# A change to a kernel

A Trainium2 kernel in raw Bass. Each change is traced through the code before it is run; then its result is given, and at the end why.

## The inputs

From the reference program:

~~~python
D_MODEL = 1024
BATCH = 1
SEQ = 1024
DEPTH = 1
DEC_BATCH = 8
DEC_SEQ = 1
PAST_LEN = 1024
PAGE_SIZE = 128
NSA_HEADS = 8
NSA_KV_HEADS = 2
HEAD_DIM = 64
NSA_GROUP = NSA_HEADS // NSA_KV_HEADS
NSA_WIDTH = NSA_HEADS * HEAD_DIM
KV_WIDTH = NSA_KV_HEADS * HEAD_DIM
CMP_BLOCK = 32
SLC_BLOCK = 64
SLC_TOPN = 16
WINDOW = 512
QUERY_BLOCK = 128
ATTN_SCALE = HEAD_DIM ** -0.5
RET_HEADS = 8
RET_KDIM = 64
RET_VDIM = 64
RET_WIDTH = RET_HEADS * RET_VDIM
RET_CHUNK = 128
ROPE_BASE = 10000.0
REL_BUCKETS = 32
REL_MAX_DIST = 1024
EPS = 1e-6
MIX_WIDTH = NSA_WIDTH + RET_WIDTH
SPLIT_WIDTHS = (NSA_WIDTH, KV_WIDTH, KV_WIDTH, KV_WIDTH, KV_WIDTH, KV_WIDTH, KV_WIDTH,
                3 * NSA_HEADS, NSA_WIDTH, RET_HEADS * RET_KDIM, RET_HEADS * RET_KDIM, RET_WIDTH, RET_WIDTH)
IN_WIDTH = sum(SPLIT_WIDTHS)
SPLIT_POINTS = tuple(int(v) for v in np.cumsum(SPLIT_WIDTHS)[:-1])
kernel_name = 'hybrid_nsa_retention_step'
_drawn_inputs = setup_inputs
def setup_inputs(seed: int = 0) -> dict:
    key = jax.random.key(seed)
    ks = jax.random.split(key, 24)
    n_pages = PAST_LEN // PAGE_SIZE
    n_phys = (DEC_BATCH * n_pages * 5) // 4
    win_buf = min(WINDOW, PAST_LEN)
    nrm = lambda k, shape, scale: jax.random.normal(k, shape, jnp.float32) * scale
    pool = (n_phys, PAGE_SIZE, NSA_KV_HEADS, HEAD_DIM)
    flat_in = CMP_BLOCK * HEAD_DIM
    return {
        'x_prompt': nrm(ks[0], (BATCH, SEQ, D_MODEL), 1.0),
        'x_sample': nrm(ks[1], (DEC_BATCH, DEC_SEQ, D_MODEL), 1.0),
        'cache_cmp_k': nrm(ks[2], pool, 1.0),
        'cache_cmp_v': nrm(ks[3], pool, 1.0),
        'cache_slc_k': nrm(ks[4], pool, 1.0),
        'cache_slc_v': nrm(ks[5], pool, 1.0),
        'cache_win_k': nrm(ks[6], (DEC_BATCH, win_buf, NSA_KV_HEADS, HEAD_DIM), 1.0),
        'cache_win_v': nrm(ks[7], (DEC_BATCH, win_buf, NSA_KV_HEADS, HEAD_DIM), 1.0),
        'state_ret': nrm(ks[8], (DEC_BATCH, RET_HEADS, RET_KDIM, RET_VDIM), 1.0),
        'page_table': jax.random.permutation(ks[9], n_phys)[:DEC_BATCH * n_pages].reshape(DEC_BATCH, n_pages).astype(jnp.int32),
        'norm_g': 1.0 + nrm(ks[10], (D_MODEL,), 0.02),
        'w_in': nrm(ks[11], (D_MODEL, IN_WIDTH), D_MODEL ** -0.5),
        'q_norm_g': 1.0 + nrm(ks[12], (HEAD_DIM,), 0.02),
        'k_norm_g': 1.0 + nrm(ks[13], (HEAD_DIM,), 0.02),
        'cmp_pe_k': nrm(ks[14], (CMP_BLOCK, HEAD_DIM), 0.1),
        'cmp_w1_k': nrm(ks[15], (flat_in, HEAD_DIM), flat_in ** -0.5),
        'cmp_w2_k': nrm(ks[16], (HEAD_DIM, HEAD_DIM), HEAD_DIM ** -0.5),
        'cmp_pe_v': nrm(ks[17], (CMP_BLOCK, HEAD_DIM), 0.1),
        'cmp_w1_v': nrm(ks[18], (flat_in, HEAD_DIM), flat_in ** -0.5),
        'cmp_w2_v': nrm(ks[19], (HEAD_DIM, HEAD_DIM), HEAD_DIM ** -0.5),
        'rel_bias': nrm(ks[20], (REL_BUCKETS, NSA_HEADS), 0.5),
        'ret_gn_g': 1.0 + nrm(ks[21], (RET_WIDTH,), 0.02),
        'w_out': nrm(ks[22], (MIX_WIDTH, D_MODEL), MIX_WIDTH ** -0.5),
    }
def setup_inputs(seed=0):
    import zlib
    import numpy as np
    out = dict(_drawn_inputs(seed))
    spreads = {}
    factors = {'cache_slc_k': 6.616,
     'cache_slc_v': 5.36,
     'q_norm_g': 8.0,
     'k_norm_g': 2.808,
     'cmp_pe_k': 8.0,
     'cmp_pe_v': 6.726,
     'rel_bias': 2.704,
     'ret_gn_g': 7.542}
    for name, (base, spread) in spreads.items():
        noise = np.random.default_rng([zlib.crc32(name.encode()), seed]).standard_normal(out[name].shape)
        drawn = base * np.exp(spread * noise) if base else spread * noise
        out[name] = jnp.asarray(drawn.astype(out[name].dtype))
    for name, factor in factors.items():
        out[name] = (out[name] * factor).astype(out[name].dtype)
    return out
~~~

## The kernel

This version passes the check below. Parts that the changes do not touch are left out, as marked.

~~~python
import math
from contextlib import ExitStack
import numpy as np
import concourse.bass as bass
from concourse import mybir
from concourse.alu_op_type import AluOpType as ALU
ACT = mybir.ActivationFunctionType
AX = mybir.AxisListType.X
F32 = mybir.dt.float32
F32R = mybir.dt.float32r
I32 = mybir.dt.int32
P = 128
# ... lines 13 to 16 left out
B = 8
# ... lines 18 to 85 left out
def layout(nc, s):
    m = Memory(nc, 16512)
    s.ident = m.put("ident", [P, P])
# ... lines 89 to 123 left out
    s.raw_a = Memory(nc, s.w_region).put("raw_pages_a", [P, FIRST, PAGES, P])
    s.c_first = [nc.alloc_semaphore(name=f"c_first{u}") for u in range(FIRST)]
def normalise_x(nc, s, io):
# ... lines 127 to 134 left out
    with ExitStack() as ctx:
# ... lines 136 to 139 left out
        norm_ready, turned, high_ready, low_ready = (
            sem("norm_ready"), sem("turned"), sem("high_ready"), sem("low_ready"))
# ... lines 142 to 146 left out
        def _(sp):
            for t in range(NT):
                if t >= XS:
                    sp.wait_ge(turned, 2 * (t - XS + 1))
# ... lines 151 to 166 left out
        def _(pool):
            nc.gpsimd.memset(relx[32:33, :], MASK).then_inc(mask_set, 1)
            pool.wait_ge(mask_set, 1)
            nc.gpsimd.memset(s.ident[:], 0.0).then_inc(ident_ready, 1)
            pool.wait_ge(ident_ready, 1)
            nc.gpsimd.affine_select(out=s.ident[:], in_=s.ident[:], compare_op=ALU.not_equal, fill=1.0, base=0,
# ... lines 173 to 180 left out
        def _(act):
# ... lines 182 to 190 left out
            def high(t):
                n = rows_of(t)
                for half in range(2):
                    i = 2 * t + half
                    act.wait_ge(turned, i + 1)
# ... lines 196 to 246 left out
        def _(pe):
            pe.wait_ge(ident_ready, 2)
            for t in range(NT):
                n = rows_of(t)
                pe.wait_ge(norm_ready, t + 1)
                for half in range(2):
# ... lines 253 to 255 left out
                    for j in range(4):
                        k = 4 * half + j
                        last = nc.tensor.transpose(s.ps[:, i % 4, P * j:P * j + n],
                                                   xt[0:n, t % XS, P * k:P * k + P], s.ident[0:n, 0:n])
                    last.then_inc(turned, 1)
# ... lines 261 to 274 left out
def project(nc, s, io):
# ... lines 276 to 302 left out
    with ExitStack() as ctx:
# ... lines 304 to 326 left out
        def _(sp):
# ... lines 328 to 344 left out
            for g in range(NG):
                if g + 1 < NG:
                    load_w(g + 1)
                for t in range(NT):
# ... lines 349 to 372 left out
                    if kind == "zn" and t < 2 * FIRST:
# ... lines 374 to 404 left out
        def _(pool):
# ... lines 406 to 409 left out
            def root(i, n, width, mean, done):
                pool.wait_ge(mean, i + 1)
                nc.gpsimd.tensor_tensor(s.stat[0:n, 8:8 + width], s.stat[0:n, 8:8 + width],
                                        view(s.small[0:n, S_HALF:S_HALF + 1], [0, width]), ALU.pow).then_inc(done, 1)
# ... lines 414 to 713 left out
        def _(pe):
# ... lines 715 to 735 left out
            def turn_ret(t):
# ... lines 737 to 741 left out
                for bank, src in ((3, s.qr), (4, s.kr)):
                    for j in range(4):
                        last = nc.tensor.transpose(s.ps[:, bank, P * j:P * j + P], src[:, t, P * j:P * j + P], s.ident[:])
# ... lines 745 to 759 left out
                if c >= 1:
                    pe.wait_ge(r_state, c)
                    pe.wait_ge(cen_ready, c)
                for h in range(H):
                    out = s.ps[:, 7, HD * h:HD * h + HD]
                    nc.tensor.matmul(out, scd[:, h, :], vr[:, c % 2, HD * h:HD * h + HD], start=True, stop=False)
                    last = nc.tensor.matmul(out, qdt[:, h // 2, :], state[:, h, :], start=False, stop=True)
                last.then_inc(r_out, 1)
                pe.wait_ge(r_kd, c + 1)
                if c + 1 < TT:
                    pe.wait_ge(r_qdt, c + 2)
                for j in range(4):
                    last = nc.tensor.matmul(s.ps[:, 3, P * j:P * j + P], kd[:, P * j:P * j + P], vr[:, c % 2, P * j:P * j + P],
                                            start=True, stop=True)
                last.then_inc(r_grown, 1)
            def post(i):
                kind, t = kind_of(i), i % NT
                n = rows_of(t)
                st = s.st[0:n, i % 2, :]
                one = s.ident[0:n, 0:n]
                pe.wait_ge(k_norm, norm_index(kind, t) + 1)
                low_before = {"q": 2 * t, "wg": 2 * NT + t, "kv": 3 * NT + t}[kind]
                if low_before:
                    pe.wait_ge(k_low, low_before)
                def doubled(bank, at, src):
                    return nc.tensor.transpose(s.ps[:, bank, at:at + P], src, one)
                if kind == "wg":
                    if t < TT:
                        for h in range(HKV):
                            last = doubled(3, P * h, s.sq[:, 256 + P * h:256 + P * h + P])
                    else:
                        last = nc.tensor.transpose(s.ps[:, 3, 0:B], st[:, 0:KVW], one)
                    last.then_inc(k_turned, 1)
                if kind == "kv":
                    for j in range(2):
                        last = nc.tensor.transpose(s.ps[:, 3, P * j:P * j + n], st[:, KVW * j:KVW * j + KVW], one)
                    last.then_inc(k_turned, 1)
                    if t < TT:
                        for h in range(HKV):
                            last = doubled(4, P * h, s.sq[:, 256 + P * h:256 + P * h + P])
                    else:
                        last = nc.tensor.transpose(s.ps[:, 4, 0:B], st[:, 2 * KVW:3 * KVW], one)
                    last.then_inc(k_turned, 1)
                if kind == "q":
                    if t < TT:
                        for half in range(2):
                            for j in range(4):
                                last = doubled(3 + half, P * j, qd[:, i % 2, P * (4 * half + j):P * (4 * half + j) + P])
                            last.then_inc(k_turned, 1)
                    else:
                        for j in range(G):
                            last = nc.tensor.transpose(s.ps[:, 3, B * j:B * j + B], qd[0:n, i % 2, P * j:P * j + P], one)
                            if j % 2:
                                last.then_inc(k_turned, 1)
            for i in range(n_idx):
                kind, t = kind_of(i), i % NT
                if kind == "vr" and t < TT:
                    turn_ret(t)
                proj(i)
                if kind == "vr":
                    if t < TT:
                        score(t)
                    if t >= 1:
                        out_ret(t - 1)
                if i >= 1 and post_evac_kind(i - 1):
                    post(i - 1)
def retention_norm(nc, s, dve, own, cen, n, bank, out_sem, out_value, free_sem, free_value, cen_ready, gn_sq, gn_mean):
    heads = lambda ap: view(ap, [HD, H], [1, HD])
    dve.wait_ge(out_sem, out_value)
    if free_value >= 1:
        dve.wait_ge(free_sem, free_value)
    own.step(nc.vector.tensor_reduce(s.stat[0:n, 0:H], heads(bank[0:n]), AX, ALU.add))
    own.sync()
    own.step(nc.vector.tensor_scalar(s.stat[0:n, 16:24], s.stat[0:n, 0:H], 1.0 / HD, None, ALU.mult))
    own.sync()
    nc.vector.tensor_tensor(heads(cen[0:n, 0:1]), heads(bank[0:n]), view(s.stat[0:n, 16:17], [1, H], [0, HD]),
                            ALU.subtract).then_inc(cen_ready, 1)
    dve.wait_ge(gn_sq, out_value)
    own.step(nc.vector.tensor_reduce(s.stat[0:n, 0:H], heads(s.sq[0:n, 0:1]), AX, ALU.add))
    own.sync()
# ... lines 840 to 846 stand in the diff
    s.ck_l = m.put("ck_low", [P, HKV, NBP], F32R)
    s.cv_bd = m.put("cv_blocks", [P, HKV, G, HD])
    s.cks = m.put("ck_sample", [P, NBS])
    s.cvs = m.put("cv_sample", [P, 2, KVW])
    s.d_region = m.at
    s.short = Memory(nc, s.rq_region + 4 * H * T).put("bias_short", [P, H, 2 * NBP])
    m.at = s.x_region
    s.raw_at = m.at
    s.raw = m.put("w_out_raw", [P, KT, 512])
    s.kraw = m.put("keys_raw", [P, 2, PAGES + 4, P])
    s.after_kraw = m.at
    s.w_first = [nc.alloc_semaphore(name=f"o_w_in{k}") for k in range(KT)]
    s.k_first = [nc.alloc_semaphore(name=f"d_keys_first{b}") for b in range(2)]
def compress(nc, s, io):
    m = Memory(nc, s.x_region)
    w1 = m.put("w1_blocks", [P, 2, CB, P])
    raw_b = m.put("raw_pages_b", [P, SLOTS - FIRST, PAGES, P])
    w2 = m.put("w2_blocks", [P, 2, P])
    hid = m.put("hidden", [P, 2, NBS + NBP])
    sq = m.put("c_squares", [P, 3, KVW])
    nat = m.put("ck_natural", [P, 2, KVW])
    dup = m.put("ck_doubled", [P, HKV, 2, HD])
    stat = m.put("c_stats", [P, 32])
    assert m.at <= s.w_region
    kcs = Memory(nc, s.w_region + 4 * FIRST * PAGES * P).put("kcs", [P, CB, NBS + NBP])
    assert s.w_region + 4 * FIRST * PAGES * P + 4 * CB * (NBS + NBP) <= SB_END
    raw = lambda u: s.raw_a[:, u % SLOTS, :, :] if u % SLOTS < FIRST else raw_b[:, u % SLOTS - FIRST, :, :]
    pool_dram = [c.rearrange("n t h d -> n t (h d)") for c in (io["cache_cmp_k"], io["cache_cmp_v"])]
    with ExitStack() as ctx:
        sem = s.semaphore
        raw_in = [sem(f"c_raw_in{b}") for b in range(SLOTS)]
        raw_in_pool = [sem(f"c_raw_in_pool{b}") for b in range(SLOTS)]
        w1_in, w2_in, zeroed = [sem(f"c_w1_in{kv}") for kv in range(2)], sem("c_w2_in"), sem("c_zeroed")
        cleared = sem("c_cleared")
        short_set, short_in, prompt_kept = sem("c_short_set"), sem("c_short_in"), sem("c_prompt_kept")
        turned, evacuated, first_out, silu_out = sem("c_turned"), sem("c_evacuated"), sem("c_first_out"), sem("c_silu")
        second_out, squared, meaned, rooted = sem("c_second_out"), sem("c_squared"), sem("c_meaned"), sem("c_rooted")
        normed, key_turned, key_high, blocks_set = sem("c_normed"), sem("c_key_turned"), sem("c_key_high"), sem("c_blocks_set")
        v_steps, a_steps = sem("c_v_steps"), sem("c_a_steps")
        block = ctx.enter_context(nc.Block())
        OUT_BANK = [6, 7, 3]
        KEYS = 4
        tiles = [(P * j, P) for j in range(2)] + [(NBS, NBP)]
        w1_dram, w2_dram = (io["cmp_w1_k"], io["cmp_w1_v"]), (io["cmp_w2_k"], io["cmp_w2_v"])
        def load_pages(engine, u, some, loaded):
            kv, b = u // B, u % B
            if u >= SLOTS:
                engine.wait_ge(turned, 2 * (u - SLOTS + 1))
            for p in some:
                page = engine.value_load(s.pages[0:1, PAGES * b + p:PAGES * b + p + 1], min_val=0, max_val=N_PHYS - 1)
                engine.dma_start(raw(u)[:, p, :], pool_dram[kv][bass.ds(page, 1), :, :].rearrange("a t c -> (a t) c")).then_inc(loaded[u % SLOTS], 16)
        def load_w1(engine, kv, half):
            at = slice(HD * half, HD * half + HD)
            engine.dma_start(w1[at, kv, :, HD * half:HD * half + HD],
# ... lines 901 to 911 stand in the diff
                    at = slice(HD * half, HD * half + HD)
                    sp.dma_start(w2[at, kv, HD * half:HD * half + HD], w2_dram[kv]).then_inc(w2_in, 16)
            for u in range(SLOTS, 2 * B):
                load_pages(sp, u, SP_PAGES, raw_in)
            for a in range(P // CB):
                sp.dma_start(s.short[CB * a:CB * a + CB, :, 0:NBP], dram(io["table"], O_BLK + 3 - a, [35, CB], [L_TABLE, H], [1, NBP])).then_inc(short_in, 16)
            sp.wait_ge(short_in, 16 * (P // CB))
        @block.gpsimd
        def _(pool):
            for u in range(FIRST, SLOTS):
                load_pages(pool, u, POOL_PAGES, raw_in_pool)
            nc.gpsimd.memset(w2[:], 0.0).then_inc(zeroed, 1)
            pool.wait_ge(zeroed, 1)
            for half in range(2):
                at, off = slice(HD * half, HD * half + HD), HD * (1 - half)
                nc.gpsimd.memset(w1[at, 1, :, off:off + HD], 0.0).then_inc(zeroed, 1)
                pool.wait_ge(zeroed, 2 + half)
            nc.gpsimd.memset(s.short[:, :, NBP:2 * NBP], MASK).then_inc(short_set, 1)
            for u in range(SLOTS, 2 * B):
                load_pages(pool, u, POOL_PAGES, raw_in_pool)
            pool.wait_ge(short_set, 1)
            pool.wait_ge(prompt_kept, 2)
            nc.gpsimd.memset(s.cv_bd[:], 0.0).then_inc(blocks_set, 1)
            pool.wait_ge(blocks_set, 1)
            for j, (_, n) in enumerate(tiles):
                pool.wait_ge(meaned, j + 1)
                nc.gpsimd.tensor_tensor(stat[0:n, 8 * j + 4:8 * j + 6], stat[0:n, 8 * j + 4:8 * j + 6],
                                        view(s.small[0:n, S_HALF:S_HALF + 1], [0, 2]), ALU.pow).then_inc(rooted, 1)
                pool.wait_ge(rooted, j + 1)
# ... lines 941 to 951 stand in the diff
                act.wait_ge(first_out, 2 * kv + 2)
                nc.scalar.activation(hid[:, kv, :], s.ps[:, 4 + kv, 0:NBS + NBP], ACT.Silu).then_inc(silu_out, 1)
                if kv == 1:
                    act.wait_ge(key_turned, 1)
                    nc.scalar.activation(s.ck_h[:], view(s.ps[:, KEYS, 2 * P:2 * P + 1], [P, HKV], [1, NBP]), ACT.Copy).then_inc(key_high, 1)
                for j, (_, n) in enumerate(tiles):
                    act.wait_ge(second_out, 3 * kv + j + 1)
                    if kv == 0:
                        nc.scalar.activation(sq[0:n, j, :], s.ps[0:n, OUT_BANK[j], 0:KVW], ACT.Square).then_inc(squared, 1)
                    elif j < 2:
                        own.step(nc.scalar.activation(s.cvs[:, j, :], s.ps[:, OUT_BANK[j], 0:KVW], ACT.Copy))
                    else:
                        act.wait_ge(blocks_set, 1)
                        for g in range(G):
                            for h in range(HKV):
                                own.step(nc.scalar.activation(s.cv_bd[NBP * g:NBP * g + NBP, h, g, :],
                                                              s.ps[0:NBP, OUT_BANK[2], HD * h:HD * h + HD], ACT.Copy))
            own.sync()
        @block.vector
        def _(dve):
            own = Chain(dve, v_steps)
            def keep_prompt(kv):
                nc.vector.tensor_copy(kcs[:, :, NBS:NBS + NBP], s.kct[:, kv, :].rearrange("p (i n) -> p i n", i=CB)).then_inc(prompt_kept, 1)
            def evacuate(u):
                kv, b = u // B, u % B
                if kv == 1 and b % 4 == 0:
                    dve.wait_ge(first_out, b // 4 + 1)
                for half in range(2):
                    i = 2 * u + half
                    dve.wait_ge(turned, i + 1)
                    nc.vector.tensor_tensor(view(kcs[:, 0, NBP * b + 16 * half:NBP * b + 16 * half + 1], [1, 16], [NBS + NBP, CB]),
                                            view(s.ps[:, i % 3, 0:1], [CB, 16], [1, CB]),
                                            view(s.pet[:, kv, 0:1], [0, 16], [1, CB]), ALU.add).then_inc(evacuated, 1)
            def key_means():
                for j, (_, n) in enumerate(tiles):
                    dve.wait_ge(squared, j + 1)
                    own.step(nc.vector.tensor_reduce(stat[0:n, 8 * j:8 * j + 2], view(sq[0:n, j, 0:1], [HD, 2], [1, HD]), AX, ALU.add))
                    own.sync()
                    nc.vector.tensor_scalar(stat[0:n, 8 * j + 4:8 * j + 6], stat[0:n, 8 * j:8 * j + 2], 1.0 / HD, EPS, ALU.mult, ALU.add).then_inc(meaned, 1)
            def key_norms():
                for j, (_, n) in enumerate(tiles):
                    bank = s.ps[0:n, OUT_BANK[j], :]
                    dve.wait_ge(rooted, j + 1)
                    for h in range(HKV):
                        src, scale = bank[:, HD * h:HD * h + HD], stat[0:n, 8 * j + 4 + h:8 * j + 5 + h]
                        if j < 2:
                            own.step(nc.vector.scalar_tensor_tensor(nat[0:n, j, HD * h:HD * h + HD], src, scale, s.kgain[0:n, :], ALU.mult, ALU.mult))
                        else:
                            own.step(nc.vector.scalar_tensor_tensor(dup[0:n, h, :, :], view(src, [0, 2], [1, HD]), scale,
                                                                    view(s.kgain[0:n, :], [0, 2], [1, HD]), ALU.mult, ALU.mult))
                own.sync()
                dve.sem_inc(normed, 1)
            for half in range(2):
                at, off = slice(HD * half, HD * half + HD), HD * (1 - half)
                nc.vector.memset(w1[at, 0, :, off:off + HD], 0.0).then_inc(cleared, 1)
            for u in range(2 * B):
                if u % B == 4:
                    keep_prompt(u // B)
                evacuate(u)
                if u == B + 5:
                    key_means()
            key_norms()
            dve.wait_ge(key_high, 1)
            own.step(nc.vector.tensor_copy(s.cks[:], s.ps[:, KEYS, 0:2 * P]))
            own.step(nc.vector.tensor_tensor(s.ck_l[:], view(s.ps[:, KEYS, 2 * P:2 * P + 1], [P, HKV], [1, NBP]), f32(s.ck_h[:]), ALU.subtract))
# ... lines 1017 to 1037 stand in the diff
                    if kv == 0:
                        pe.wait_ge(cleared, 2)
                    else:
                        pe.wait_ge(zeroed, 3)
                else:
# ... lines 1043 to 1048 stand in the diff
                if kv == 0:
                    pe.wait_ge(w2_in, 64)
                else:
                    pe.wait_ge(normed, 1)
                pe.wait_ge(silu_out, kv + 1)
                for j, (c0, n) in enumerate(tiles):
                    nc.tensor.matmul(s.ps[0:n, OUT_BANK[j], 0:KVW], hid[:, kv, c0:c0 + n], w2[:, kv, :], start=True, stop=True).then_inc(second_out, 1)
            def turn_keys():
                pe.wait_ge(normed, 1)
                for j in range(2):
                    nc.tensor.transpose(s.ps[:, KEYS, P * j:P * j + P], nat[:, j, :], s.ident[:])
                for h in range(HKV):
# ... lines 1061 to 1071 stand in the diff
            second(1)
R_ = B * H
def attend_prompt(nc, s, io):
    RP, BANKS = 3, (4, 5, 7)
    m = Memory(nc, s.x_region)
    lf = m.put("full_logits", [P, H, T])
    full = m.put("bias_full", [P, H, T])
    short = s.short
    lw = m.put("window_logits", [P, H, WIN + P])
    lc = m.put("block_logits", [P, H * NBP])
    pt = m.put("weights_turned", [P, RP, HKV, 512])
    ptc = m.put("block_weights", [P, H * NBP])
    ot = m.put("out_turned", [P, 2, 512])
    part = m.put("branch_out", [P, 2, 512])
    yt = m.put("y_tile", [P, 2, 512])
    zt = m.put("z_tile", [P, 2, 512])
    st = m.put("a_stats", [P, 128])
    one = m.put("ident_rounded", [P, P], F32R)
    edge = m.put("edge_mask", [P, P])
    edge_r = m.put("edge_mask_rounded", [P, P], F32R)
    assert m.at <= SB_END, m.at
    units, groups, items, due = [], [], [], []
    for t in range(TT):
        for br in ("f", "w"):
            n = t + 1 if br == "f" else min(t, WIN // P) + 1
            gi = len(groups)
            if br == "f":
                units.append((t, "c", 0, 2))
                due.append(len(items))
            before = len(items)
            if gi:
                items += [(gi - 1, b) for b in range(groups[gi - 1][3])]
                if groups[gi - 1][1] == "f":
                    items.append((gi - 1, "c"))
            fresh = len(items) - before
            first_unit = len(units)
            units += [(t, br, h, n) for h in range(H)]
            due += [before + -(-fresh * max(0, j - 1) // (H - 2)) for j in range(H)]
            groups.append((t, br, first_unit, n))
    n_u, n_g = len(units), len(groups)
    items += [(n_g - 1, b) for b in range(groups[-1][3])]
    n_k = len(items)
    due += [n_k]
    items_to = [max(k for k, it in enumerate(items) if it[0] == gi and it[1] != "c") + 1 for gi in range(n_g)]
    c_item = [next(k for k, it in enumerate(items) if it == (2 * t, "c")) for t in range(TT)]
    out_of = lambda k: items[k][0] if 0 <= k < n_k and items[k][1] != "c" and k + 1 == items_to[items[k][0]] else None
    LW, LO, LB, LS = 2, 2, 4, 5
    HALF = T // 2
    NEAR = T - 2 * P
    S_MIN, S_C, S_SUMS, S_SCALE, S_SUM = 0, 16, 48, 64, 80
    tail = LS + 1
    ring = []
    for k in range(n_k + tail):
        if k < n_k:
            ring += [((k, "c"), False)] if items[k][1] == "c" else [((k, 0), True), ((k, 1), False)]
        if 0 <= k - LW < n_k and items[k - LW][1] == "c":
            ring.append(((k - LW, "sum"), False))
        if out_of(k - LB) is not None:
            ring.append(((k - LB, "out"), False))
    turn_of = {key: r for r, (key, _) in enumerate(ring)}
    taken_by = lambda r: sum(1 for q in range(r + 1) if ring[q][1] == ring[r][1])
    last_of = lambda gi: items_to[gi] - 1
    bank = lambda *key: s.ps[:, BANKS[turn_of[key] % 3], :]
    turned_to = lambda *key: sum(1 for q in range(turn_of[key] + 1) if ring[q][0][1] != "sum")
    with ExitStack() as ctx:
        sem = s.semaphore
        near_in, middle_in, far_in, edge_set, edge_kept = sem("near_in"), sem("middle_in"), sem("far_in"), sem("edge_set"), sem("edge_kept")
        z_in = [sem(f"z_in{b}") for b in range(2)]
        scored, biased, exped, c_ready = sem("scored"), sem("biased"), sem("exped"), sem("c_ready")
        turned, taken_a, taken_v = sem("a_turned"), sem("a_taken_a"), sem("a_taken_v")
        weighed, out_kept, scaled, parted = sem("weighed"), sem("a_out_kept"), sem("a_scaled"), sem("a_parted")
        y_added, y_ready = sem("a_y_added"), sem("a_y_ready")
        y_out = [sem(f"a_y_out{b}") for b in range(2)]
        v_steps = sem("a_v_steps")
        block = ctx.enter_context(nc.Block())
        @block.sync
        def _(sp):
            rows = lambda h, first: io["skew"][bass.ds(h, 1), first:first + P * L_FULL].rearrange("a (p c) -> (a p) c", c=L_FULL)
            with sp.Fori(0, H) as h:
                sp.dma_start(full[:, bass.ds(h, 1), NEAR:T].rearrange("p a c -> p (a c)"), rows(h, P - 1 + NEAR)[:, 0:T - NEAR]).then_inc(near_in, 16)
# ... lines 1152 to 1162 left out
            sp.wait_ge(turned, turned_to(last_of(n_g - 2), 1))
            for k in range(KT):
                sp.dma_start(s.raw[:, k, :], io["w_out"][P * k:P * k + P, 0:512]).then_inc(s.w_first[k], 16)
# ... lines 1166 to 1192 left out
        def _(act):
# ... lines 1194 to 1207 left out
            def keep(k):
                if items[k][1] == "c":
                    return
                act.wait_ge(turned, turned_to(k, 0))
# ... lines 1212 to 1214 left out
            def keep_out(gi):
                act.wait_ge(weighed, items_to[gi])
                if gi >= 2:
                    act.wait_ge(turned, turned_to(last_of(gi - 2), "out"))
                nc.scalar.activation(ot[:, gi % 2, :], s.ps[:, 6, :], ACT.Copy).then_inc(out_kept, 1)
            nc.scalar.activation(one[:], s.ident[:], ACT.Copy).then_inc(edge_kept, 1)
            act.wait_ge(edge_set, 2)
            nc.scalar.activation(edge_r[:], edge[:], ACT.Copy).then_inc(edge_kept, 1)
            done = 0
            for i in range(n_u + 1):
# ... lines 1225 to 1227 left out
                for k in range(done, upto):
# ... lines 1229 to 1233 left out
                done = upto
        @block.vector
        def _(dve):
# ... lines 1237 to 1242 left out
            def bias(u):
# ... lines 1244 to 1246 left out
                if br == "c":
                    if t >= 1:
                        dve.wait_ge(turned, turned_to(c_item[t - 1], "c"))
# ... lines 1250 to 1260 left out
                else:
                    j = 0 if br == "f" else 1
                    lg = lf if br == "f" else lw
                    if t >= 1 and h == 0:
                        dve.wait_ge(turned, turned_to(last_of(2 * (t - 1) + j), 1))
# ... lines 1266 to 1283 left out
            def keep(k):
                gi, b = items[k]
                if b == "c":
                    dve.wait_ge(turned, turned_to(k, "c"))
# ... lines 1288 to 1291 left out
                dve.wait_ge(turned, turned_to(k, 1))
# ... lines 1293 to 1304 left out
            def branch_out(gi):
# ... lines 1306 to 1314 left out
                dve.wait_ge(turned, turned_to(last_of(gi), "out"))
# ... lines 1316 to 1324 left out
            done = 0
            for i in range(n_u + 1):
# ... lines 1327 to 1331 left out
                for k in range(done, upto):
# ... lines 1333 to 1339 left out
                done = upto
            dve.wait_ge(y_ready, TT)
        @block.tensor
        def _(pe):
# ... lines 1344 to 1373 left out
            def turn(k):
                gi, b = items[k]
                t, br, u0, n = groups[gi]
                if b == "c":
                    pe.wait_ge(exped, u0)
                    to = claim(k, "c")
                    for half in range(2):
                        last = nc.tensor.transpose(to[:, P * half:P * half + P], lc[:, P * half:P * half + P], s.ident[:])
                    last.then_inc(turned, 1)
                    return
                pe.wait_ge(exped, u0 + H)
                lg = lf if br == "f" else lw
                for kv in range(HKV):
                    to = claim(k, kv)
                    for g in range(G):
                        last = nc.tensor.transpose(to[:, P * g:P * g + P], lg[:, G * kv + g, P * b:P * b + P], s.ident[:])
                    last.then_inc(turned, 1)
# ... lines 1391 to 1410 left out
            def give_back(gi):
                pe.wait_ge(out_kept, gi + 1)
                to = claim(last_of(gi), "out")
                for g in range(G):
                    last = nc.tensor.transpose(to[:, P * g:P * g + P], ot[:, gi % 2, P * g:P * g + P], s.ident[:])
                last.then_inc(turned, 1)
            done = 0
            for i in range(n_u + 1):
# ... lines 1419 to 1421 left out
                for k in range(done, upto):
                    if k < n_k:
                        turn(k)
# ... lines 1425 to 1429 left out
                done = upto
def finish(nc, s, io):
# ... lines 1432 to 1438 left out
    raw, kraw, pages = s.raw, s.kraw, s.pages
# ... lines 1440 to 1496 left out
    with ExitStack() as ctx:
# ... lines 1498 to 1507 left out
        turned, taken_v, taken_a, scored = sem("d_turned"), sem("d_taken_v"), sem("d_taken_a"), sem("d_scored")
# ... lines 1509 to 1518 left out
        def load_pages(engine, b, some, tile, pool, done):
            for p in some:
                page = engine.value_load(pages[0:1, PAGES * b + p:PAGES * b + p + 1], min_val=0, max_val=N_PHYS - 1)
                engine.dma_start(tile(p), pool[bass.ds(page, 1), :, :].rearrange("a t c -> (a t) c")).then_inc(done, 16)
        def load_keys(engine, b, some, done):
            engine.wait_ge(turned, turn_of["k", b - 2, 2] + 1)
            load_pages(engine, SAMPLE[b], some, lambda p: kraw[:, b % 2, p, :], pools[0], done[b % 2])
        def load_values(engine, b, some):
            load_pages(engine, b, some, lambda p: value(b, p), pools[1], v_in[b])
# ... lines 1528 to 1531 left out
        def _(sp):
# ... lines 1533 to 1535 left out
            def load_y(t):
                if t >= 2:
                    sp.wait_ge(turned, turn_of["y", t - 2, 1] + 1)
# ... lines 1539 to 1591 left out
        def _(pool):
# ... lines 1593 to 1596 left out
            for half in range(2):
# ... lines 1598 to 1603 left out
                nc.gpsimd.tensor_copy(both[at, :], s.ident[at, at]).then_inc(zero_c, 1)
# ... lines 1605 to 1624 left out
            pool.wait_ge(turned, turn_of["y", 6, 1] + 1)
# ... lines 1626 to 1629 left out
        def _(act):
            def load_w(k):
                act.wait_ge(w_low, k + 1)
                act.dma_start(raw[:, k, :], io["w_out"][P * k:P * k + P, 512:1024]).then_inc(w_in[k], 16)
            def split_w(g, k):
                act.wait_ge(w_in[k] if g else s.w_first[k], 16)
                nc.scalar.activation(wh[:, k, 512 * g:512 * g + 512], raw[:, k, :], ACT.Copy).then_inc(w_high, 1)
            def keep_keys(b):
                act.wait_ge(turned, turn_of["k", b, 1] + 1)
# ... lines 1639 to 1641 left out
            def high(t):
# ... lines 1643 to 1645 left out
                for half in range(2):
                    act.wait_ge(turned, turn_of["y", t, half] + 1)
# ... lines 1648 to 1663 left out
            for i in range(LAST):
# ... lines 1665 to 1677 left out
                if 8 <= i <= 11:
                    b, part = 6 + (i - 8) // 2, i % 2
                    act.wait_ge(scored, B // 2 if b == 7 else 3)
                    act.wait_ge(turned, turn_of["k", 7, 2] + 1)
# ... lines 1682 to 1686 left out
        def _(dve):
            own = Chain(dve, v_steps)
            step, sync, tt, ts = own.step, own.sync, nc.vector.tensor_tensor, nc.vector.tensor_scalar
            def low_w(g, k):
                dve.wait_ge(w_high, KT * g + k + 1)
                cols = slice(512 * g, 512 * g + 512)
                tt(wl[:, k, cols], raw[:, k, :], f32(wh[:, k, cols]), ALU.subtract).then_inc(w_low, 1)
            def keep_keys(b):
                if b >= 2:
                    dve.wait_ge(scored, b // 2)
                for part in (0, 2):
                    dve.wait_ge(turned, turn_of["k", b, part] + 1)
# ... lines 1699 to 1729 left out
            def retained_norm():
                dve.wait_ge(turned, turn_of["r", 0] + 1)
# ... lines 1732 to 1804 left out
            def weights_turned():
                dve.wait_ge(turned, turn_of["p", 0] + 1)
                nc.vector.tensor_copy(pts[:], view(bank("p", 0)[:, 0:1], [R_, PAGES], [1, R_])).then_inc(taken_v, 1)
                dve.wait_ge(turned, turn_of["p", 1] + 1)
# ... lines 1809 to 1837 left out
            for i in range(LAST):
# ... lines 1839 to 1866 left out
                if i == 15:
                    dve.wait_ge(ys_in, 32)
                    dve.wait_ge(turned, turn_of["y", 6, 1] + 1)
# ... lines 1870 to 1875 left out
        def _(pe):
# ... lines 1877 to 1881 left out
            def turn_keys(b):
# ... lines 1883 to 1887 left out
                for part in range(3):
                    to = claim("k", b, part)
                    for j in range(4):
                        last = nc.tensor.transpose(to[:, P * j:P * j + P], kraw[:, b % 2, 4 * part + j, :], s.ident[:])
                    last.then_inc(turned, 1)
# ... lines 1893 to 1902 left out
            def turn_y(t):
# ... lines 1904 to 1909 left out
                for half in range(2):
                    to = claim("y", t, half)
                    for j in range(4):
                        k = 4 * half + j
                        last = nc.tensor.transpose(to[:, P * j:P * j + n], yt[0:n, t % 2, P * k:P * k + P], s.ident[0:n, 0:n])
                    last.then_inc(turned, 1)
# ... lines 1916 to 1929 left out
            def turn_weights():
                pe.wait_ge(s_scaled, 1)
                to = claim("p", 0)
                for j in range(PAGES):
                    last = nc.tensor.transpose(to[:, R_ * j:R_ * j + R_], sc[:, P * j:P * j + P], s.ident[0:R_, 0:R_])
                last.then_inc(turned, 1)
                pe.wait_ge(s_scaled, 2)
                to = claim("p", 1)
                for j in range(4):
                    nc.tensor.transpose(to[:, R_ * j:R_ * j + R_], sc[:, W0 + P * j:W0 + P * j + P], s.ident[0:R_, 0:R_])
                for j, a in enumerate((N1, W0 + WIN)):
                    nc.tensor.transpose(to[0:B, 256 + R_ * j:256 + R_ * j + R_], sc[:, a:a + B], s.ident[0:R_, 0:R_])
                nc.tensor.transpose(to[:, 384:384 + R_], pc[:].rearrange("p a c -> p (a c)"), s.ident[0:R_, 0:R_]).then_inc(turned, 1)
# ... lines 1943 to 1970 left out
            for i in range(LAST):
# ... lines 1972 to 1978 left out
                if i == 3:
                    pe.wait_ge(ro_ready, 1)
                    nc.tensor.matmul(claim("r", 0)[0:R_, 0:HD], both[:], ro[:], start=True, stop=True).then_inc(turned, 1)
# ... lines 1982 to 1998 left out
    with nc.psum_tensor("ps", [P, 8, 512], F32) as ps:
        s.ps = ps
# ... lines 2001 to 2017 left out
    half = HD // 2
# ... lines 2019 to 2093 left out
~~~

## The check

Each version is built for the chip and then run in the instruction-level simulator with its race detector on. The run must end, and the outputs must be finite and agree with the reference within bounds. A version can fail by a data race, a semaphore race, a deadlock, NaN or inf, wrong values, a read of memory that it has not written, or a refusal by the build. The simulator fills memory that was never written with NaN and refuses most reads of bytes that still belong to an earlier tile.

## Change 1, to the kernel above

~~~diff
--- before.py
+++ after.py
@@ -840,7 +840,7 @@
     nc.vector.tensor_scalar(s.stat[0:n, 8:16], s.stat[0:n, 0:H], 1.0 / HD, EPS, ALU.mult, ALU.add).then_inc(gn_mean, 1)
 SAMPLE = [0, 4, 1, 5, 2, 6, 3, 7]
 SLOTS, FIRST = 8, 4
-SP_PAGES, ACT_PAGES, POOL_PAGES = range(0, 3), range(3, 6), range(6, 8)
+SP_PAGES, ACT_PAGES, POOL_PAGES = range(0, 3), range(3, 5), range(5, 8)
 def persistent_compressed(nc, s):
     m = Memory(nc, s.kct_region)
     s.ck_h = m.put("ck_high", [P, HKV, NBP], F32R)
@@ -901,11 +901,9 @@
                              dram(w1_dram[kv], 0, [HD, HD], [HD * HD, CB], [1, HD])).then_inc(w1_in[kv], 16)
         @block.sync
         def _(sp):
-            load_pages(sp, FIRST, SP_PAGES, raw_in)
             load_w1(sp, 0, 0)
-            for u in range(FIRST + 1, SLOTS):
+            for u in range(FIRST, SLOTS):
                 load_pages(sp, u, SP_PAGES, raw_in)
-            load_w1(sp, 1, 0)
             sp.wait_ge(zeroed, 1)
             for kv in range(2):
                 for half in range(2):
@@ -941,11 +939,11 @@
         @block.scalar
         def _(act):
             own = Chain(act, a_steps)
-            load_pages(act, FIRST, ACT_PAGES, raw_in)
             load_w1(act, 0, 1)
-            for u in range(FIRST + 1, SLOTS):
+            for u in range(FIRST, SLOTS):
                 load_pages(act, u, ACT_PAGES, raw_in)
-            load_w1(act, 1, 1)
+            for half in range(2):
+                load_w1(act, 1, half)
             for u in range(SLOTS, 2 * B):
                 load_pages(act, u, ACT_PAGES, raw_in)
             for kv in range(2):
@@ -1017,21 +1015,23 @@
             own.sync()
         @block.tensor
         def _(pe):
-            def turn(u):
+            def landed(u):
                 if u < FIRST:
                     pe.wait_ge(s.c_first[u], 16 * PAGES)
                 else:
                     loads = u // SLOTS + (1 if u % SLOTS >= FIRST else 0)
                     pe.wait_ge(raw_in[u % SLOTS], 16 * (PAGES - len(POOL_PAGES)) * loads)
                     pe.wait_ge(raw_in_pool[u % SLOTS], 16 * len(POOL_PAGES) * loads)
-                for half in range(2):
-                    i = 2 * u + half
-                    if i >= 3:
-                        pe.wait_ge(evacuated, i - 2)
-                    for j in range(4):
-                        last = nc.tensor.transpose(s.ps[:, i % 3, P * j:P * j + P], raw(u)[:, 4 * half + j, :], s.ident[:])
-                    last.then_inc(turned, 1)
-            def first(kv, half):
+            def turn_half(i):
+                u, half = i // 2, i % 2
+                if half == 0:
+                    landed(u)
+                if i >= 3:
+                    pe.wait_ge(evacuated, i - 2)
+                for j in range(4):
+                    last = nc.tensor.transpose(s.ps[:, i % 3, P * j:P * j + P], raw(u)[:, 4 * half + j, :], s.ident[:])
+                last.then_inc(turned, 1)
+            def first(kv, half, then):
                 cols = slice(0, NBS // 2) if half == 0 else slice(NBS // 2, NBS + NBP)
                 if half == 0:
                     pe.wait_ge(w1_in[kv], 32)
@@ -1043,6 +1043,8 @@
                     pe.wait_ge(prompt_kept, kv + 1)
                 pe.wait_ge(evacuated, 2 * B * kv + B * (half + 1))
                 for i in range(CB):
+                    if then and i % 4 == 0:
+                        turn_half(then + i // 4)
                     last = nc.tensor.matmul(s.ps[:, 4 + kv, cols], w1[:, kv, i, :], kcs[:, i, cols], start=(i == 0), stop=(i == CB - 1))
                 last.then_inc(first_out, 1)
             def second(kv):
@@ -1061,11 +1063,12 @@
                     at = 2 * P + P * h
                     last = nc.tensor.transpose(s.ps[:, KEYS, at:at + NBP], dup[0:NBP, h, :, :].rearrange("p a d -> p (a d)"), s.ident[0:NBP, 0:NBP])
                 last.then_inc(key_turned, 1)
+            for i in range(B):
+                turn_half(i)
             for kv in range(2):
                 for half in range(2):
-                    for b in range(4):
-                        turn(B * kv + 4 * half + b)
-                    first(kv, half)
+                    done = 2 * B * kv + B * (half + 1)
+                    first(kv, half, done if done < 4 * B else None)
                     if kv == 1 and half == 0:
                         second(0)
             turn_keys()
~~~

### Trace

1. Hunks in order.
 - `ACT_PAGES` becomes 3..4 and `POOL_PAGES` 5..7. This touches raw page tiles, `raw_in` and `raw_in_pool`.
 - SP loads `load_w1(sp, 0, 0)`, then pages of u=4..7. It no longer loads `w1` for kv=1.
 - ACT issues its own `w1` half, then pages, then both halves of kv=1. This touches `w1` and `w1_in[1]`.
 - PE: `turn` splits into `landed` and `turn_half(i)`. `first` gains `then` and issues a half-turn before every fourth matmul. This touches PSUM banks 0..2 and 4+kv, `turned`, `evacuated` and `kcs`.
 - The driver runs half-turns 0..7, then four `first` calls carrying 8..15, 16..23, 24..31 and nothing.

2. Do the page counts still balance? SP gives 3 and ACT 2, so `raw_in` gains 5·16=80 per load, and the wait is `16 * (PAGES - len(POOL_PAGES)) * loads` = 80·loads. Pool gives 3, so 48·loads matches `raw_in_pool`. For u=8..11 the slot is 0..3 and loads=1. For u=12..15 loads=2, giving 160 and 96. The three ranges cover 0..7 once. Any uses of these ranges in `project` and `finish` are left out and stay undecided.

3. Is `w1_in[1]` complete at 32? Both halves come from ACT at 16 each, and the wait is for the full 32, so it can pass only once both DMAs have landed. The halves write diagonal blocks (partitions 64·half, columns 64·half). Pool's memsets write the opposite columns, and `pe.wait_ge(zeroed, 3)` covers them. `w1_in[0]` still gets 16 from SP and 16 from ACT.

4. Is page slot reuse still guarded? Page loads of u=8 wait `turned >= 2`, and those of u=12 wait `turned >= 10`, which is reached after half-turn 9, the last reader of u=4. `turned` still rises by one per half in order, and matmuls and transposes complete in program order on PE, so the guard holds.

5. Do the interleaved transposes disturb the open accumulation? The group sits in bank 4 or 5; transposes go to `i % 3`, banks 0..2. The Trainium skill's PSUM page says a `first_mm` clears bits only in its own 2 KiB bank, so the sums in bank 4+kv survive. DVE's evacuation reads bank i%3. Half-turn i rewrites that bank only after `evacuated >= i-2`, which covers half i-3. For i=8 the wait is 6, covering halves 0..5.

6. `first(0, 0, 8)`: it waits `evacuated >= 8` and reads columns 0..127 of `kcs` (NBS=256, NBP=32). Half-turns 8..15 go out before matmuls 0, 4, ..., 28. DVE meanwhile evacuates u=4..7 into columns 128..255 and runs `keep_prompt(0)` into 256..287. Neither overlaps the columns read.

7. `first(0, 1, 16)`: it waits `prompt_kept >= 1` and `evacuated >= 16`, and each matmul reads `kcs[:, i, 128:288]`. DVE's u=8 waits `first_out >= 1`, which `first(0,0)` has given. It then writes columns 0..31 for b=0, up to 127 for b=3. These are disjoint from 128..287.

8. What does DVE do after u=11? The loop reaches u=12, and `u % B == 4` runs `keep_prompt(1)` before `evacuate(12)`. It writes `kcs[:, :, NBS:NBS + NBP]`, columns 256..287 for all 32 values of i. The wait `first_out >= 2` lies inside `evacuate(12)`, after that copy. Which wait orders the copy after `first(0,1)`?

9. The latest PE fact DVE has is `dve.wait_ge(turned, 24)`, from u=11, half 1. Before the change, half-turn 23 was issued after all of `first(0,1)`, so that wait also covered its matmuls. Now half-turn 23 is `then + i // 4` = 16+7 at i=28, and matmuls i=28, 29, 30 and 31 follow it. They read `kcs[:, 28..31, 128:288]`, including 256..287. Their completion is carried by `first_out` = 2, which DVE has not awaited. The copy of kv=1's prompt data and these four reads are unordered. Depending on timing, the copy may come after the reads through the remaining evacuations, but no semaphore says so. This is a write-after-read data race on SBUF.

10. `first(1, 0, 24)`: it waits `evacuated >= 24`, and half-turns 24..31 lie inside it. Half-turn 27 waits for 25, which u=12 supplies after `first_out >= 2`, already given. Half-turn 30 waits for 28, supplied by u=13. Half-turn 31, at i=28, waits `evacuated >= 29`, which is u=14, half 0.

11. Does DVE reach u=14? After `evacuate(13)` the count is 28 and `u == B + 5` runs `key_means()`, starting with `dve.wait_ge(squared, 1)`. ACT raises `squared` after `second_out >= 1`, from `second(0)`. PE issues `second(0)` only after `first(1, 0, ...)` returns. PE waits on DVE for 29, DVE on ACT, ACT on PE: a closed cycle. Formerly u=12..15 were turned after `second(0)`, which broke it. This deadlock is certain too.

12. Remaining driver items: `first(1,1)` passes `None` because done=32 equals 4·B, so no turn exceeds 31. A falsy `then` never stands for a real index, since the smallest is 8. No operand changes its type or space.

13. Weighing: two faults stand. The missing order between `keep_prompt(1)` and matmuls 28..31 of `first(0,1)` exists on every schedule and is met during the pass over kv=0. The cycle through `key_means` closes only later, at half-turn 31 in `first(1,0)`. A detector judging by ordering should report the `kcs` race before the queues stall; if it needed a real overlap in time, the hang would show instead. The forecast is a data race, with deadlock as the close alternative.

Verdict before the run: it fails with a data race (chance of passing: 2 in 100).

### Result

The version failed with a data race.

~~~text
RaceCondition: Single-core race (core 0)
WRITE(kcs_5484) without proper synchronization with prior op READ(kcs_5484) which is PE instruction #2373, but this WRITE is only synchronized with PE instructions through #2372.
Prior Instruction I-7224 :  PE Matmult out=[dt.float32@ps_set+2176:[[4096, 128], [1, 160]]] in=[dt.float32@kcs_5484_set+8192:[[9216, 128], [1, 160]], dt.float32@w1_blocks_5476_set+3584:[[8192, 128], [1, 128]]] start_tensor_calc=False stop_tensor_calc=False tile_size=(128, 128) tile_position=(0, 0) 
Current Instruction I-6975 : DVE TensorCopy out=[dt.float32@kcs_5484_set+256:[[9216, 128], [288, 32], [1, 32]]] in=[dt.float32@kct_62_set+1024:[[2048, 128], [1, 1024]]]  update:S[c_prompt_kept]++1
~~~

## Trying a fix

Step 9 found this: WRITE I-6975 is keep_prompt(1) on kcs, READ is PE #2373, matmul 28 of first(0, 1), synchronized only through #2372. A first_out wait before the copy cures it. Step 11's deadlock also needs cure: key_means must follow evacuate(14), whose first half supplies evacuated 29.

~~~diff
--- before.py
+++ after.py
@@ -970,4 +970,6 @@
             own = Chain(dve, v_steps)
             def keep_prompt(kv):
+                if kv == 1:
+                    dve.wait_ge(first_out, 2)
                 nc.vector.tensor_copy(kcs[:, :, NBS:NBS + NBP], s.kct[:, kv, :].rearrange("p (i n) -> p i n", i=CB)).then_inc(prompt_kept, 1)
             def evacuate(u):
@@ -1007,5 +1009,5 @@
                     keep_prompt(u // B)
                 evacuate(u)
-                if u == B + 5:
+                if u == B + 6:
                     key_means()
             key_norms()
~~~

first(0, 1) needs evacuated only up to 21 for half-turn 23, already supplied, so the new wait closes no cycle. Half-turn 31 gets its 29 from u=14, first(1, 0) ends, second(0) feeds squared, and evacuate(15) follows key_means before first(1, 1) asks for 32. The remaining risk lies in any left-out uses of the changed page ranges in finish. A pass is likely. Chance of passing: 86 in 100.

The patched version passed the check.

The run ended without a race or a deadlock, so the copy is now ordered after `first(0, 1)` and every wait is met, and the new page split passes; it was not run on a chip. The patch cures the race and the cycle, but no run tested either hunk alone. It gives up any overlap of the kv=1 prompt copy with the end of `first(0, 1)` and puts `key_means` after u=14. "key_means must follow evacuate(14)" is too strong: `second(0)` before `first(1, 0)` would also break the cycle.

## Why change 1 failed

The deciding rule, from the message, is that a write needs synchronisation with a prior read; the architecture overview page of the Trainium skill calls unsynced concurrent access to the same memory a real hazard. In the passing kernel u=8..11 were turned after all of `first(0,1)`, so `turned` covered its reads.

For the second fault the rule is that no wait may need work held behind its own result. Turning u=12..15 after `second(0)` kept to it.

Whether the chip's copy would overtake four matmuls depends on timing, since evacuation 23 runs first. The cycle would likely hang the chip too (not run).

The trace in hindsight. The forecast was right, and step 9 decided it. The result settles which of step 13's two faults is reported first: the race. The message speaks of missing synchronisation and does not say whether the two accesses overlapped in time. Step 11's cycle agrees with the code but was never run by itself, since the race stopped the run first. The patched version lacks it, because `key_means()` now comes after `evacuate(14)`. Step 2 left any other uses of the page ranges undecided because lines are left out; the verdict did not rest on them, and the patched version passes with the new ranges.

To carry over. When transposes are interleaved into a matmul group, recheck every consumer that used the transposes' semaphore as proof that the whole group had finished reading, and check whether a later group now waits on work held behind its own result.
